# A change to a kernel

A Trainium2 kernel in Tile. Each change is traced through the code before it is run; then its result is given, and at the end why.

## The inputs

From the reference program:

~~~python
D_MODEL = 2048
BATCH = 1
SEQ = 256
DEPTH = 1
DEC_BATCH = 8
DEC_SEQ = 8
PAST_LEN = 2048
PAGE_SIZE = 128
RET_WIDTH = D_MODEL // 2
SGU_WIDTH = D_MODEL - RET_WIDTH
RET_HEADS = 8
RET_DK = RET_WIDTH // RET_HEADS
RET_DV = RET_WIDTH // RET_HEADS
SGU_GROUPS = 8
SGU_CH = SGU_WIDTH // SGU_GROUPS
CHUNK = 128
D_FF = 4 * D_MODEL
IN_WIDTH = 4 * RET_WIDTH + 2 * SGU_WIDTH
ROPE_THETA = 10000.0
EPS = 1e-6
kernel_name = "hybrid_retention_sgu_decoder_step"
_drawn_inputs = setup_inputs
def setup_inputs(seed: int = 0) -> dict:
    key = jax.random.key(seed)
    ks = jax.random.split(key, 24)
    f32 = jnp.float32
    nrm = lambda k, shape, s: jax.random.normal(k, shape, f32) * s
    return {
        "x_prompt": nrm(ks[0], (BATCH, SEQ, D_MODEL), 1.0),
        "x_sample": nrm(ks[1], (DEC_BATCH, DEC_SEQ, D_MODEL), 1.0),
        "state_ret": nrm(ks[2], (DEPTH, DEC_BATCH, RET_HEADS, RET_DK, RET_DV), 0.1),
        "c_prompt": nrm(ks[3], (BATCH, D_MODEL), 1.0),
        "c_sample": nrm(ks[4], (DEC_BATCH, D_MODEL), 1.0),
        "w_ada": nrm(ks[5], (DEPTH, D_MODEL, 6 * D_MODEL), D_MODEL ** -0.5),
        "b_ada": nrm(ks[6], (DEPTH, 6 * D_MODEL), 0.02),
        "g_pre_mix": 1.0 + nrm(ks[7], (DEPTH, D_MODEL), 0.02),
        "g_post_mix": 1.0 + nrm(ks[8], (DEPTH, D_MODEL), 0.02),
        "g_pre_ffn": 1.0 + nrm(ks[9], (DEPTH, D_MODEL), 0.02),
        "g_post_ffn": 1.0 + nrm(ks[10], (DEPTH, D_MODEL), 0.02),
        "w_in": nrm(ks[11], (DEPTH, D_MODEL, IN_WIDTH), D_MODEL ** -0.5),
        "w_s": nrm(ks[12], (DEPTH, SGU_GROUPS, CHUNK, CHUNK), 0.5 * CHUNK ** -0.5),
        "b_s": 1.0 + nrm(ks[13], (DEPTH, SGU_GROUPS, CHUNK), 0.02),
        "ln_g": 1.0 + nrm(ks[14], (DEPTH, SGU_WIDTH), 0.02),
        "ln_b": nrm(ks[15], (DEPTH, SGU_WIDTH), 0.02),
        "w_o": nrm(ks[16], (DEPTH, RET_WIDTH + SGU_WIDTH, D_MODEL), (RET_WIDTH + SGU_WIDTH) ** -0.5),
        "w_ff1": nrm(ks[17], (DEPTH, D_MODEL, D_FF), D_MODEL ** -0.5),
        "w_ff2": nrm(ks[18], (DEPTH, D_FF, D_MODEL), D_FF ** -0.5),
    }
def setup_inputs(seed=0):
    import zlib
    import numpy as np
    out = dict(_drawn_inputs(seed))
    spreads = {}
    factors = {'g_post_mix': 15.0,
     'g_pre_ffn': 54.34,
     'g_post_ffn': 81.103,
     'b_s': 61.833,
     'ln_g': 24.243,
     'ln_b': 23.996}
    for name, (base, spread) in spreads.items():
        noise = np.random.default_rng([zlib.crc32(name.encode()), seed]).standard_normal(out[name].shape)
        drawn = base * np.exp(spread * noise) if base else spread * noise
        out[name] = __import__('jax').numpy.asarray(drawn.astype(out[name].dtype))
    for name, factor in factors.items():
        out[name] = (out[name] * factor).astype(out[name].dtype)
    return out
~~~

## The kernel

This version passes the check below.

~~~python
import math
from contextlib import ExitStack
import numpy as np
import concourse.bass as bass
from concourse import mybir
from concourse._compat import with_exitstack
F32 = mybir.dt.float32
F32R = mybir.dt.float32r
AF = mybir.ActivationFunctionType
ALU = mybir.AluOpType
P = 128
D = 2048
KB = D // P
TP = 256
NB = 8
NS = 8
TS = NB * NS
T = TP + TS
H = 8
DK = 128
PAST = 2048
FF = 4 * D
NC_FF = 4
EPS = 1e-6
NSLOT = 104
NRAW = 4
NHALF = 3
EXTRA_LAST = 16
EXTRA_G = 1
EXTRA_O = 1
EXTRA_MID = 2
GATE_AT = 14
WL_POOL = 2
NPOOL = 4
CHUNKS = [1, 1, 2, 4, 8]
N_ORDER = [40 + i for i in range(8)]
for _h in range(8):
    N_ORDER += [_h, 8 + _h, 16 + _h]
U_ORDER = [32 + i for i in range(8)]
U_EARLY = True
if U_EARLY:
    N_ORDER += U_ORDER
    G_ORDER = [24 + i for i in range(8)]
else:
    G_ORDER = U_ORDER + [24 + i for i in range(8)]
ZT = len(N_ORDER)
def _per_piece(ci):
    return 8 if ci == 0 else 16 // CHUNKS[ci]
def _w_in_pieces():
    out, k0 = [], 0
    for ci, kc in enumerate(CHUNKS):
        nt = _per_piece(ci)
        for q in range(0, ZT, nt):
            out.append((list(range(k0, k0 + kc)), N_ORDER[q : q + nt]))
        k0 += kc
    return out + [(list(range(KB)), [t]) for t in G_ORDER]
def _ada_groups():
    pre, k0 = [], 0
    for kc in CHUNKS:
        if kc == 1:
            pre.append([KB + k0, k0])
        else:
            pre += [[KB + k, KB + k + 1, k, k + 1] for k in range(k0, k0 + kc, 2)]
        k0 += kc
    gt1 = [[2 * KB + 4 * q + j for j in range(4)] for q in range(4)]
    ffn = [[4 * KB + k, 4 * KB + k + 1, 3 * KB + k, 3 * KB + k + 1] for k in range(0, KB, 2)]
    gt2 = [[5 * KB + 4 * q + j for j in range(4)] for q in range(4)]
    return pre, gt1, ffn, gt2
@with_exitstack
def hybrid_step(ctx: ExitStack, tc, A, O):
    nc = tc.nc
    slots = ctx.enter_context(tc.tile_pool(name="slots", bufs=NSLOT))
    wp = ctx.enter_context(tc.tile_pool(name="wp", bufs=2))
    cp = ctx.enter_context(tc.tile_pool(name="cp", bufs=1))
    tp = ctx.enter_context(tc.tile_pool(name="tp", bufs=4))
    ps_acc = ctx.enter_context(tc.tile_pool(name="ps_acc", bufs=4, space=bass.MemoryType.PSUM))
    ps_ada = ctx.enter_context(tc.tile_pool(name="ps_ada", bufs=1, space=bass.MemoryType.PSUM))
    ps_sm = ctx.enter_context(tc.tile_pool(name="ps_sm", bufs=3, space=bass.MemoryType.PSUM))
    uid = [0]
    def nm(s):
        uid[0] += 1
        return f"{s}_{uid[0]}"
    def slot(s="z", dt=F32, shape=(P, T)):
        return slots.tile(list(shape), dt, tag="slot", name=nm(s))
    def small(s="sm"):
        return ps_sm.tile([P, 512], F32, tag="sm", name=nm(s))
    V, S, G, PE = nc.vector, nc.scalar, nc.gpsimd, nc.tensor
    ROT, LNB = V, G
    def tt(out, a, b, op, eng=None):
        (eng or V).tensor_tensor(out=out, in0=a, in1=b, op=op)
    def sam(t):
        return t[:, TP:T].rearrange("p (b s) -> p b s", b=NB)
    def smod(m, f):
        return m[:, f, 1:9].unsqueeze(2).broadcast_to([P, NB, NS])
    eps = cp.tile([P, 1], F32, name="eps")
    V.memset(eps, EPS)
    cT = cp.tile([P, KB, 9], F32, name="cT")
    S.dma_start(cT, A["c"])
    csil = cp.tile([P, KB, 32], F32, name="csil")
    V.memset(csil, 0.0)
    S.activation(csil[:, :, 0:9], cT, AF.Silu)
    warm = cp.tile([P, 1], F32, name="warm")
    S.activation(warm, csil[:, 0, 0:1], AF.Abs_reciprocal_sqrt, bias=eps)
    vec = cp.tile([P, 160], F32, name="vec")
    S.dma_start(vec, A["vec"])
    cst = cp.tile([P, A["cst"].shape[1]], F32, name="cst")
    S.dma_start(cst, A["cst"])
    ident = cst[:, 0:128]
    ones = cst[:, 128:256]
    sel = cst[:, 384:416]
    sdec = cst[:, 272:288]
    crs = cst[:, 288:352].rearrange("p (h s) -> p h s", h=H)
    bm = cst[:, 352:384].rearrange("p (q b) -> p q b", q=4)
    bada = vec[:, 0:96]
    gvec = [vec[:, 96 + 16 * i : 112 + 16 * i] for i in range(4)]
    b1 = cp.tile([P, 96], F32, name="b1")
    V.tensor_scalar_add(b1, bada, 1.0)
    A1, SH1, G1, A2, SH2, G2 = [
        cp.tile([P, KB, 9], F32, name=n) for n in ("A1", "SH1", "G1", "A2", "SH2", "G2")
    ]
    mods = [SH1, A1, G1, SH2, A2, G2]
    def rsqrt_(out, var, n):
        y, a = [slot("rq") if n == T else tp.tile([P, n], F32, tag=f"rq{n}", name=nm("rq")) for _ in range(2)]
        S.activation(y, var, AF.Abs_reciprocal_sqrt, bias=eps)
        V.scalar_tensor_tensor(out=a, in0=y, scalar=-0.5, in1=y, op0=ALU.mult, op1=ALU.mult)
        V.scalar_tensor_tensor(out=a, in0=var, scalar=EPS, in1=a, op0=ALU.add, op1=ALU.mult)
        V.scalar_tensor_tensor(out=out, in0=a, scalar=1.5, in1=y, op0=ALU.add, op1=ALU.mult)
    def mean_part(pm, q, first, last):
        PE.matmul(pm[:, :T], ones, q, start=first, stop=last)
    def mean_rsqrt(parts, pm=None):
        if pm is None:
            pm = small("pm")
            for i, q in enumerate(parts):
                mean_part(pm, q, i == 0, i == len(parts) - 1)
        r = slot("r")
        rsqrt_(r, pm[:, :T], T)
        return r
    ada_piece = [0]
    def ada_group(feats):
        ncol = P * len(feats)
        nk = 2048 // ncol
        acc = None
        for pc in range(KB // nk):
            w = wp.tile([P, 2048], F32, tag="raw", bufs=NRAW, name=nm("adaw"))
            nc.sync.dma_start(w, A["w_ada"][ada_piece[0]])
            ada_piece[0] += 1
            if acc is None:
                acc = ps_ada.tile([P, 512], F32, tag="ada", name=nm("ada"))
            for k in range(nk):
                kb = pc * nk + k
                j = kb % 4
                PE.matmul(
                    acc[32 * j : 32 * j + 32, :ncol],
                    csil[:, kb, :],
                    w[:, k * ncol : (k + 1) * ncol],
                    start=kb < 4,
                    stop=kb >= KB - 4,
                    tile_position=(0, 32 * j),
                )
            if pc == KB // nk - 1:
                nf = len(feats)
                part = wp.tile([P, 512], F32, tag="part", name=nm("part"))
                V.transpose(part[:, :ncol], acc[:, :ncol])
                pv = part[:, :ncol].rearrange("p (i q r) -> p i q r", i=nf, q=4)
                pt = small("adaT")
                for q in range(4):
                    PE.matmul(pt[32 * q : 32 * q + 32, : 9 * nf], sel, pv[:, :, q, 0:9], start=True, stop=True, tile_position=(0, 32 * q))
                for i, f in enumerate(feats):
                    six, kb = f // KB, f % KB
                    src = pt[:, 9 * i : 9 * i + 9]
                    dst = mods[six][:, kb, :]
                    if six in (0, 3):
                        V.tensor_scalar(dst, src, bada[:, f : f + 1], None, op0=ALU.add)
                    else:
                        sc = (b1 if six in (1, 4) else bada)[:, f : f + 1]
                        gi = {1: 0, 2: 1, 4: 2, 5: 3}[six]
                        V.tensor_scalar(dst, src, sc, gvec[gi][:, kb : kb + 1], op0=ALU.add, op1=ALU.mult)
            yield
    def ada_seq(groups):
        for g in groups:
            yield from ada_group(g)
    def steps(it, n):
        for _ in range(n):
            next(it, None)
    def load_w(src, ncol=KB, eng=None):
        w = wp.tile([P, 2048], F32, tag="raw", bufs=NRAW, name=nm("raw"))
        nc.sync.dma_start(w[:, : P * ncol], src)
        blocks = []
        for c0 in range(0, ncol, 8):
            n = P * min(8, ncol - c0)
            wh = wp.tile([P, 1024], F32R, tag="wh", bufs=NHALF, name=nm("wh"))
            wl = wp.tile([P, 1024], F32R, tag="wl", bufs=NHALF, name=nm("wl"))
            r = w[:, P * c0 : P * c0 + n]
            S.copy(wh[:, :n], r)
            tt(wl[:, :n], r, wh[:, :n].bitcast(F32), ALU.subtract, eng)
            for i in range(0, n, P):
                blocks.append((wh[:, i : i + P], wl[:, i : i + P]))
        return blocks
    def mm3(acc, w, a, start, stop):
        wh, wl = w
        ah, al = a
        PE.matmul(acc[:, :T], wh, ah, start=start, stop=False)
        PE.matmul(acc[:, :T], wh, al, start=False, stop=False)
        PE.matmul(acc[:, :T], wl, ah, start=False, stop=stop)
    def new_acc():
        return ps_acc.tile([P, 512], F32, tag="acc", name=nm("acc"))
    def split(src, eng=None):
        hi, lo = slot("hi", F32R), slot("lo", F32R)
        S.copy(hi, src)
        tt(lo, src, hi.bitcast(F32), ALU.subtract, eng)
        return hi, lo
    def modulate(xt, r, Am, Sm, f, eng=None):
        t = slot("mt")
        V.scalar_tensor_tensor(out=t[:, :TP], in0=xt[:, :TP], scalar=Am[:, f, 0:1], in1=r[:, :TP], op0=ALU.mult, op1=ALU.mult)
        eng = eng or G
        tt(t[:, TP:], xt[:, TP:], r[:, TP:], ALU.mult, eng)
        tt(sam(t), sam(t), smod(Am, f), ALU.mult, eng)
        tt(sam(t), sam(t), smod(Sm, f), ALU.add, eng)
        hi, lo = slot("hi", F32R), slot("lo", F32R)
        S.activation(hi[:, :TP], t[:, :TP], AF.Identity, bias=Sm[:, f, 0:1])
        S.copy(hi[:, TP:], t[:, TP:])
        hb = hi.bitcast(F32)
        V.scalar_tensor_tensor(out=lo[:, :TP], in0=t[:, :TP], scalar=Sm[:, f, 0:1], in1=hb[:, :TP], op0=ALU.add, op1=ALU.subtract)
        tt(lo[:, TP:], t[:, TP:], hb[:, TP:], ALU.subtract)
        return hi, lo
    k0s = [sum(CHUNKS[:i]) for i in range(len(CHUNKS))]
    g_pre, g_gt1, g_ffn, g_gt2 = _ada_groups()
    ada_a, ada_b = ada_seq(g_pre), ada_seq(g_gt1 + g_ffn)
    ada_c = ada_seq(g_gt2)
    x = [slot("x") for _ in range(KB)]
    for i in range(KB):
        (G if i % 3 == 2 else nc.sync).dma_start(x[i], A["x"][i])
    sqx = []
    for i in range(KB):
        sq = slot("sq")
        if i % 2 == 0:
            S.activation(sq, x[i], AF.Square)
            sqx.append(sq)
        else:
            tt(sq, x[i], x[i], ALU.mult)
            tt(sqx[-1], sqx[-1], sq, ALU.add)
            if i % 4 == 3:
                tt(sqx[-2], sqx[-2], sqx[-1], ALU.add)
                sqx.pop()
    r1 = mean_rsqrt(sqx)
    steps(ada_a, 2 * CHUNKS[0])
    gateT = [None] * 8
    rope = {}
    sg = {}
    def sgu_loads():
        def ld(n, cols, src, rows=P):
            t = slot(n)
            nc.sync.dma_start(t[:rows, :cols], src)
            return t
        sg["lng"] = [ld("lng", 256, A["ln_g"][j].partition_broadcast(P)) for j in range(4)]
        sg["lnb"] = [ld("lnb", 256, A["ln_b"][j].partition_broadcast(P)) for j in range(4)]
        sg["tri"] = ld("tri", 192, A["tri"])
        sg["ws"] = [ld("ws", 256, A["w_s"][j]) for j in range(4)]
        sg["wss"] = [ld("wss", 256, A["w_ss"][j], TS) for j in range(2)]
        sg["bs"] = [ld("bs", 256, A["b_s"][j].partition_broadcast(P)) for j in range(4)]
        for n in ("cos", "sin"):
            rope[n] = ld(n, T, A[n])
    def sgu(vs):
        lng, lnb, tri = sg["lng"], sg["lnb"], sg["tri"]
        for j in range(4):
            w = sg["ws"][j][:, :256].rearrange("p (g t) -> p g t", g=2)
            tt(w, w, tri[:, :P].unsqueeze(1).broadcast_to([P, 2, P]), ALU.mult, G)
        for j in range(2):
            w = sg["wss"][j][:TS, :256].rearrange("p (g t) -> p g t", g=4)
            tt(w, w, tri[:TS, P : P + TS].unsqueeze(1).broadcast_to([TS, 4, TS]), ALU.mult, G)
        for j in range(8):
            S.activation(vs[j], vs[j], AF.Gelu_apprx_tanh)
        rows = [P, P, TS]
        gv = [[slot("gv") for _ in range(4)] for _ in range(3)]
        st = [tp.tile([P, 4, 6], F32, tag="st", name=nm("st")) for _ in range(3)]
        mv = cp.tile([P, 3, 2], F32, name="sgu_mv")
        V.memset(mv, 1.0)
        rs = cp.tile([P, 3], F32, name="sgu_rs")
        for t in range(3):
            n = rows[t]
            for j in range(4):
                pt = small("gvT")
                for e in range(2):
                    PE.transpose(pt[:n, P * e : P * (e + 1)], vs[2 * j + e][:, P * t : P * t + n], ident)
                S.copy(gv[t][j][:n, :256], pt[:n, :256])
                V.bn_stats(st[t][:n, j, :], gv[t][j][:n, :256])
            V.bn_aggr(mv[:n, t, :], st[t][:n])
        rsqrt_(rs, mv[:, :, 1], 3)
        for t in (2, 0, 1):
            n = rows[t]
            for j in range(4):
                g = gv[t][j][:n, :256]
                V.tensor_scalar(g, g, mv[:n, t, 0:1], rs[:n, t : t + 1], op0=ALU.subtract, op1=ALU.mult)
                tt(g, g, lng[j][:n, :256], ALU.mult, G)
                tt(g, g, lnb[j][:n, :256], ALU.add, LNB)
                if t == 2:
                    nc.sync.dma_start(O["v"][j], g)
        sg["gv"] = gv
    def sgu_gate():
        gv = sg.pop("gv")
        for j in range(4):
            ws, wss, bs = sg["ws"][j], sg["wss"][j // 2], sg["bs"][j]
            for e in range(2):
                pg = small("gate")
                cs = slice(P * e, P * (e + 1))
                for t in range(2):
                    PE.matmul(pg[:, P * t : P * (t + 1)], gv[t][j][:, cs], ws[:, cs], start=True, stop=True)
                PE.matmul(pg[:, TP:T], gv[2][j][:TS, cs], wss[:TS, TS * (2 * (j % 2) + e) : TS * (2 * (j % 2) + e + 1)], start=True, stop=True)
                gt = slot("gate")
                tt(gt[:, :TP].rearrange("p (c t) -> p c t", c=2), pg[:, :TP].rearrange("p (c t) -> p c t", c=2),
                   bs[:, cs].unsqueeze(1).broadcast_to([P, 2, P]), ALU.add)
                tt(sam(gt), pg[:, TP:T].rearrange("p (b s) -> p b s", b=NB),
                   bs[:, P * e : P * e + NS].unsqueeze(1).broadcast_to([P, NB, NS]), ALU.add)
                gateT[2 * j + e] = gt
    def rot(q):
        sw = slot("sw")
        S.copy(sw[0:64, :], q[64:128, :])
        S.copy(sw[64:128, :], q[0:64, :])
        tt(q, q, rope["cos"], ALU.mult)
        tt(sw, sw, rope["sin"], ALU.mult, ROT)
        tt(q, q, sw, ALU.add)
    oT = [None] * 8
    q_pad = [cp.tile([P, 272], F32, name=f"q_pad{i}") for i in range(2)]
    s_pad = [cp.tile([P, P], F32, name=f"s_pad{i}") for i in range(2)]
    for t in q_pad + s_pad:
        G.memset(t, 0.0)
    def ijs(a):
        return a.rearrange("p (i j s) -> p i j s", i=2, j=4)
    def rows_ijs(a):
        return a.rearrange("p (j c) -> p j c", j=4)[:, :, 0:16].rearrange("p j (i s) -> p i j s", i=2)
    def ret_pair(qkv, pr, o, mv):
        kts, vts = slot("kts"), slot("vts")
        outp = slot("stp")
        os_ = slot("os")
        s0s, qs = [], []
        for e in range(2):
            h = 2 * pr + e
            q, k, v = qkv[e]
            rot(q)
            rot(k)
            s0 = [slot("s0") for _ in range(4)]
            for i in range(4):
                nc.sync.dma_start(s0[i][:, :256], A["s0"][h, i])
            dm = slot("dm")
            nc.sync.dma_start(dm, A["dmask"][h])
            rw = slice(64 * e, 64 * e + 64)
            c0 = TP if e == 0 else TP - 64
            nr = 64 if e == 0 else 128
            pv = small("pv")
            for t in range(2):
                PE.transpose(pv[:, P * t : P * (t + 1)], v[:, P * t : P * (t + 1)], ident)
            PE.transpose(pv[:nr, 256:384], v[:, c0:T], ident)
            vt = slot("vt")
            V.tensor_copy(vt[:, :256], pv[:, :256])
            V.tensor_copy(vts[rw, :128], pv[rw, 256:384])
            pk = small("pk")
            for t in range(2):
                PE.transpose(pk[:, P * t : P * (t + 1)], k[:, P * t : P * (t + 1)], ident)
            PE.transpose(pk[:nr, 256:384], k[:, c0:T], ident)
            kt = slot("kt")
            for t in range(2):
                S.activation(kt[:, P * t : P * (t + 1)], pk[:, P * t : P * (t + 1)], AF.Copy, scale=sdec[:, 2 * h + t : 2 * h + t + 1])
            S.copy(kts[rw, :128], pk[rw, 256:384])
            sc = small("sc")
            PE.matmul(sc[:, 0:256], k[:, 0:128], q[:, 0:256], start=True, stop=True)
            PE.matmul(sc[:, 256:384], k[:, 128:256], q[:, 128:256], start=True, stop=True)
            PE.matmul(sc[:nr, 384:448], k[:, c0:T], q[:, TP:T], start=True, stop=True)
            sT, sT1, sp = slot("sT"), slot("sT1"), s_pad[pr % 2]
            tt(sT[:, :256], sc[:, :256], dm[:, :256], ALU.mult)
            tt(sT1[:, :128], sc[:, 256:384], dm[:, :128], ALU.mult)
            tt(rows_ijs(sp[rw, :]), ijs(sc[rw, 384:448]), ijs(dm[rw, TP:T]), ALU.mult)
            qp = q_pad[e]
            tt(qp[:].rearrange("p (i r) -> p i r", i=2)[:, :, 0:128].rearrange("p i (j c) -> p i j c", j=4)[:, :, :, 0:8],
               ijs(q[:, TP:T]), crs[:, h, :].unsqueeze(1).unsqueeze(1).broadcast_to([P, 2, 4, NS]), ALU.mult)
            po = small("po")
            PE.matmul(po[:, 0:128], sT[:, 0:128], vt[:, 0:128], start=True, stop=True)
            PE.matmul(po[:, 128:256], sT[:, 128:256], vt[:, 0:128], start=True, stop=False)
            PE.matmul(po[:, 128:256], sT1[:, 0:128], vt[:, 128:256], start=False, stop=True)
            PE.matmul(po[:, 256:384], sp[rw, :], vts[rw, :128], start=True, stop=False)
            for i in range(2):
                for j in range(4):
                    b = 4 * i + j
                    PE.matmul(po[32 * j : 32 * j + 32, 256:384], qp[:, 128 * i + 32 * j : 128 * i + 32 * j + 32],
                              s0[b // 2][:, P * (b % 2) : P * (b % 2) + P], start=False, stop=i == 1, tile_position=(0, 32 * j))
            pp = small("pp")
            for t in range(2):
                PE.matmul(pp[:, :P], kt[:, P * t : P * (t + 1)], vt[:, P * t : P * (t + 1)], start=t == 0, stop=t == 1)
            S.copy(outp[:, P * e : P * (e + 1)], pp[:, :P])
            o[h] = slot("o")
            S.copy(o[h][:, :256], po[:, :256])
            S.copy(os_[:, P * e : P * (e + 1)], po[:, 256:384])
            s6 = tp.tile([P, 3, 6], F32, tag="st6", name=nm("st6"))
            m_ = mv[:, h % 4]
            for t in range(2):
                V.bn_stats(s6[:, t, :], o[h][:, P * t : P * (t + 1)])
                V.bn_aggr(m_[:, t, :], s6[:, t, :])
            V.bn_stats(s6[:, 2, :], os_[:, P * e : P * (e + 1)])
            V.bn_aggr(m_[:, 2, :], s6[:, 2, :])
            s0s.append(s0)
        nc.sync.dma_start(O["sp"][pr], outp[:, :256])
        for i in range(4):
            ve = slot("ve")
            tt(ve[:, :256].rearrange("p (b e) -> p b e", b=2), vts[:, :128].unsqueeze(1).broadcast_to([P, 2, P]),
               bm[:, pr, 2 * i : 2 * i + 2].unsqueeze(2).broadcast_to([P, 2, P]), ALU.mult, G)
            pns = [small("pn") for _ in range(2)]
            for e in range(2):
                rw = slice(64 * e, 64 * e + 64)
                PE.matmul(pns[e][:, :256], kts[rw, :128], ve[rw, :256], start=True, stop=True)
            for e in range(2):
                h = 2 * pr + e
                g8 = float((1.0 - 2.0 ** (-5.0 - h)) ** NS)
                sb = s0s[e][i][:, :256]
                V.scalar_tensor_tensor(out=sb, in0=sb, scalar=g8, in1=pns[e][:, :256], op0=ALU.mult, op1=ALU.add)
                nc.sync.dma_start(O["ss"][h, i], sb)
        return os_
    def ret_norm(hs, o, oss, mv):
        rs = tp.tile([P, 12], F32, tag="rs12", name=nm("rs12"))
        rsqrt_(rs, mv[:].rearrange("p h t c -> p (h t) c")[:, :, 1], 12)
        for h in hs:
            os_ = oss[(h % 4) // 2]
            pt = small("oT")
            for t in range(3):
                src = o[h][:, P * t : P * (t + 1)] if t < 2 else os_[:, P * (h % 2) : P * (h % 2) + P]
                i = 3 * (h % 4) + t
                V.tensor_scalar(src, src, mv[:, h % 4, t, 0:1], rs[:, i : i + 1], op0=ALU.subtract, op1=ALU.mult)
                PE.transpose(pt[:, P * t : P * (t + 1)], src, ident)
            ot = slot("oT")
            S.copy(ot[:, :TP], pt[:, :TP])
            V.tensor_copy(ijs(ot[:, TP:]), rows_ijs(pt[:, 256:384]))
            oT[h] = ot
    z = {}
    hx = []
    pend = {"o": {}, "oss": [], "mv": None}
    mix = [None] * KB
    def mix_u(j, src):
        a = slot("act")
        S.activation(a, src, AF.Gelu_apprx_tanh)
        tt(a, a, gateT[j], ALU.mult)
        mix[8 + j] = split(a)
    def mix_g(j, src):
        a = slot("act")
        S.activation(a, src, AF.Silu)
        tt(a, a, oT[j], ALU.mult)
        mix[j] = split(a)
    def after_tile(ti):
        if ti == 7:
            sgu([z.pop(t) for t in N_ORDER[:8]])
        elif ti == GATE_AT:
            sgu_gate()
        elif ti >= 32:
            mix_u(ti - 32, z.pop(N_ORDER[ti]))
        elif ti > 7 and (ti - 8) % 6 == 5:
            pr = (ti - 8) // 6
            qkv = [[z.pop(c * 8 + 2 * pr + e) for c in range(3)] for e in range(2)]
            if pr % 2 == 0:
                pend["o"], pend["oss"] = {}, []
                pend["mv"] = tp.tile([P, 4, 3, 2], F32, tag="mv", bufs=2, name=nm("mv"))
            pend["oss"].append(ret_pair(qkv, pr, pend["o"], pend["mv"]))
            if pr % 2 == 1:
                ret_norm([2 * pr - 2, 2 * pr - 1, 2 * pr, 2 * pr + 1], pend["o"], pend["oss"], pend["mv"])
    pieces = _w_in_pieces()
    offs = [0]
    for ks, ts_ in pieces:
        offs.append(offs[-1] + P * P * len(ks) * len(ts_))
    def w_in_piece(i):
        ks, ts_ = pieces[i]
        n = len(ks) * len(ts_)
        return load_w(A["w_in"][offs[i] : offs[i + 1]].rearrange("(p c) -> p c", p=P), n, G if i < WL_POOL else V)
    piece = 0
    for ci, kc in enumerate(CHUNKS):
        k0 = k0s[ci]
        last = ci == len(CHUNKS) - 1
        for k in range(k0, k0 + kc):
            hx.append(modulate(x[k], r1, A1, SH1, k, V if ci == 0 else G))
        if last:
            sgu_loads()
        nt = _per_piece(ci)
        npc = -(-ZT // nt)
        extra = 2 * CHUNKS[ci + 1] if not last else EXTRA_LAST
        done = 0
        for g in range(npc):
            w = w_in_piece(piece)
            piece += 1
            want = extra * (g + 1) // npc
            steps(ada_b if last else ada_a, want - done)
            done = want
            for t in range(min(nt, ZT - g * nt)):
                ti = g * nt + t
                f = N_ORDER[ti]
                acc = new_acc()
                for k in range(kc):
                    mm3(acc, w[t * kc + k], hx[k0 + k], k == 0, k == kc - 1)
                if ci == 0:
                    z[f] = slot("z")
                    if ti % 3 == 2:
                        V.tensor_copy(z[f], acc[:, :T])
                    else:
                        S.copy(z[f], acc[:, :T])
                elif kc <= 2 and ti % 2 == 0:
                    tmp = slot("zt")
                    S.copy(tmp, acc[:, :T])
                    tt(z[f], z[f], tmp, ALU.add, G)
                else:
                    tt(z[f], z[f], acc[:, :T], ALU.add)
                if last:
                    after_tile(ti)
    for gi, f in enumerate(G_ORDER):
        w = w_in_piece(piece)
        piece += 1
        steps(ada_b, EXTRA_G)
        acc = new_acc()
        for k in range(KB):
            mm3(acc, w[k], hx[k], k == 0, k == KB - 1)
        (mix_u if f >= 32 else mix_g)(f % 8, acc[:, :T])
    def project(name, base, n, act, order, first4, extra, done):
        m = 0
        while m < n:
            if m == 0 and first4:
                accs = [new_acc() for _ in range(4)]
                for pc in range(4):
                    w = load_w(A[name][base + pc])
                    extra()
                    for kk in range(4):
                        k = order[4 * pc + kk]
                        for i in range(4):
                            mm3(accs[i], w[4 * kk + i], act[k], pc == 0 and kk == 0, pc == 3 and kk == 3)
                for i in range(4):
                    done(i, accs[i])
                m = 4
                continue
            w = load_w(A[name][base + m])
            extra()
            acc = new_acc()
            for i in range(KB):
                k = order[i]
                mm3(acc, w[k], act[k], i == 0, i == KB - 1)
            done(m, acc)
            m += 1
    xs = [None] * KB
    gm = [None] * KB
    sums = {}
    def add_sq(key, src, final):
        sq = slot("sq")
        S.activation(sq, src, AF.Square)
        if key not in sums:
            sums[key] = [sq]
        elif final:
            sums[key].append(sq)
        else:
            tt(sums[key][0], sums[key][0], sq, ALU.add, G)
    def scale_by(src, Gm, f):
        t = slot("gm")
        V.tensor_scalar(t[:, :TP], src[:, :TP], Gm[:, f, 0:1], None, op0=ALU.mult)
        tt(sam(t), src[:, TP:T].rearrange("p (b s) -> p b s", b=NB), smod(Gm, f), ALU.mult)
        return t
    def done_o(m, acc):
        add_sq("m", acc[:, :T], m == KB - 1)
        gm[m] = scale_by(acc, G1, m)
        xs[m] = slot("x")
        nc.sync.dma_start(xs[m], A["x"][m])
    ks_o = list(range(8, 16)) + list(range(8))
    nat = list(range(KB))
    project("w_o", 0, KB, mix, ks_o, True, lambda: steps(ada_b, EXTRA_O), done_o)
    w0 = load_w(A["w_ff1"][0])
    rm = mean_rsqrt(sums["m"])
    x1 = xs
    pm1 = small("pm")
    for f in list(range(KB - NPOOL, KB)) + list(range(KB - NPOOL)):
        e = V if f < KB - NPOOL else G
        tt(gm[f], gm[f], rm, ALU.mult, e)
        tt(xs[f], xs[f], gm[f], ALU.add, e)
        if e is G:
            tt(gm[f], x1[f], x1[f], ALU.mult, G)
        else:
            S.activation(gm[f], x1[f], AF.Square)
            if f % 4 == 3:
                steps(ada_b, 1)
    for f in range(KB):
        mean_part(pm1, gm[f], f == 0, f == KB - 1)
    r2 = mean_rsqrt(None, pm1)
    steps(ada_b, EXTRA_MID)
    h2 = [modulate(x1[f], r2, A2, SH2, f) for f in range(8)]
    facc = [None] * KB
    for c in range(NC_FF):
        act = [None] * KB
        def done_1(m, acc):
            rl, a = slot("rl"), slot("a")
            S.activation(rl, acc[:, :T], AF.Relu)
            tt(a, rl, rl, ALU.mult, G)
            act[m] = split(a)
        if c == 0:
            part = [None] * KB
            for i in range(8):
                if i < 2:
                    w = load_w(A["w_ff1"][i]) if i else w0
                    if i == 0:
                        accs = [new_acc() for _ in range(4)]
                    for kk in range(4):
                        for t in range(4):
                            mm3(accs[t], w[4 * kk + t], h2[4 * i + kk], i == 0 and kk == 0, i == 1 and kk == 3)
                    done = [(t, accs[t]) for t in range(4)] if i == 1 else []
                else:
                    w = load_w(A["w_ff1"][i])
                    done = []
                    for t in range(2):
                        acc = new_acc()
                        for k in range(8):
                            mm3(acc, w[8 * t + k], h2[k], k == 0, k == 7)
                        done.append((2 * i + t, acc))
                steps(ada_b, 2)
                for m, acc in done:
                    part[m] = slot("fp")
                    S.copy(part[m], acc[:, :T])
            steps(ada_b, 100)
            h2 += [modulate(x1[f], r2, A2, SH2, f) for f in range(8, KB)]
            for i in range(8):
                w = load_w(A["w_ff1"][8 + i])
                for t in range(2):
                    m = 2 * i + t
                    acc = new_acc()
                    for k in range(8):
                        mm3(acc, w[8 * t + k], h2[8 + k], k == 0, k == 7)
                    tt(part[m], part[m], acc[:, :T], ALU.add)
                    done_1(m, part[m])
        else:
            project("w_ff1", 16 * c, KB, h2, nat, False, lambda: steps(ada_c, 1) if c < 3 else None, done_1)
        def done_2(m, acc):
            if c == 0:
                facc[m] = slot("f")
                S.copy(facc[m], acc[:, :T])
                return
            tt(facc[m], facc[m], acc[:, :T], ALU.add)
            if c == NC_FF - 1:
                add_sq("f", facc[m], m == KB - 1)
                facc[m] = scale_by(facc[m], G2, m)
        project("w_ff2", 16 * c, KB, act, nat, False, lambda: None, done_2)
    rf = mean_rsqrt(sums["f"])
    for f in range(KB):
        e = G if f % 3 == 2 else V
        tt(facc[f], facc[f], rf, ALU.mult, e)
        tt(facc[f], facc[f], x1[f], ALU.add, e)
        nc.sync.dma_start(O["y"][f], facc[f])
def _consts():
    f4 = np.float32
    inv = f4(1.0) / (10000.0 ** (np.arange(0, DK, 2) / DK)).astype(f4)
    pos = np.concatenate([np.arange(TP), np.tile(PAST + np.arange(NS), NB)]).astype(f4)
    ang = (inv[:, None] * pos[None, :]).astype(f4)
    cos = np.concatenate([np.cos(ang)] * 2, 0).astype(f4)
    sin = np.concatenate([-np.sin(ang), np.sin(ang)], 0).astype(f4)
    gam = 1.0 - 2.0 ** (-5.0 - np.arange(H, dtype=np.float64))
    sc = DK ** -0.5
    dm = np.zeros((H, P, T))
    m, n = np.arange(P)[:, None], np.arange(TP)[None, :]
    sb, ss = np.divmod(np.arange(TS), NS)
    same = (sb[:, None] == sb[None, :]) & (ss[None, :] >= ss[:, None])
    for h in range(H):
        dm[h, :, :TP] = np.where(n >= m, gam[h] ** np.maximum(n - m, 0), 0.0) * sc
        blk = np.where(same, gam[h] ** np.maximum(ss[None, :] - ss[:, None], 0), 0.0) * sc
        dm[h, :TS, TP:] = blk
        dm[h, TS:, TP:] = blk
    cst = np.zeros((P, 416))
    cst[:, 0:128] = np.eye(P)
    cst[:, 128:256] = 1.0 / D
    cst[:, 384:416] = np.tile(np.eye(32), (4, 1))
    for h in range(H):
        for t in range(2):
            cst[:, 272 + 2 * h + t] = gam[h] ** (TP - 1 - (P * t + np.arange(P))) * sc
        cst[:, 288 + 8 * h : 296 + 8 * h] = gam[h] ** (np.arange(NS) + 1.0)
    for pr in range(4):
        for b in range(NB):
            for e in range(2):
                col = np.where(sb == b, gam[2 * pr + e] ** (NS - 1.0 - ss), 0.0) * sc
                cst[64 * e : 64 * e + 64, 352 + 8 * pr + b] = col
    tri = np.zeros((P, 192))
    tri[:, :P] = np.arange(P)[None, :] >= np.arange(P)[:, None]
    tri[:TS, P:] = same
    return {"cos": cos, "sin": sin, "dmask": dm.astype(f4), "cst": cst.astype(f4), "tri": tri.astype(f4)}
def _layout(i):
    g = {k: np.asarray(v) for k, v in i.items()}
    f = np.ascontiguousarray
    r = _consts()
    x = np.concatenate([g["x_prompt"].reshape(TP, D), g["x_sample"].reshape(TS, D)], 0)
    r["x"] = f(x.T).reshape(KB, P, T)
    c = np.concatenate([g["c_prompt"].reshape(1, D), g["c_sample"].reshape(NB, D)], 0)
    r["c"] = f(c.T.reshape(KB, P, 9).transpose(1, 0, 2))
    vecs = [g["b_ada"], g["g_pre_mix"], g["g_post_mix"], g["g_pre_ffn"], g["g_post_ffn"]]
    r["vec"] = f(np.concatenate([v.reshape(-1, P) for v in vecs], 0).T)
    r["ln_g"] = f(g["ln_g"].reshape(4, 256))
    r["ln_b"] = f(g["ln_b"].reshape(4, 256))
    ws = g["w_s"][0]
    r["w_s"] = f(ws.transpose(2, 0, 1).reshape(P, 4, 256).transpose(1, 0, 2))
    wss = np.tile(ws[:, :NS, :NS].transpose(2, 0, 1), (NB, 1, NB))
    r["w_ss"] = f(wss.reshape(TS, 2, 256).transpose(1, 0, 2))
    r["b_s"] = f(g["b_s"].reshape(4, 256))
    s0 = g["state_ret"][0].reshape(4, 2, H, DK, DK)
    r["s0"] = f(s0.transpose(2, 0, 3, 1, 4).reshape(H, 4, P, 256))
    wa = g["w_ada"][0].reshape(KB, P, 96, P)
    out = []
    for gr in sum(_ada_groups(), []):
        nk = 16 // len(gr)
        blk = wa[:, :, gr, :].reshape(KB // nk, nk, P, len(gr) * P)
        out.append(blk.transpose(0, 2, 1, 3).reshape(KB // nk, P, 2048))
    r["w_ada"] = f(np.concatenate(out, 0))
    wi = g["w_in"][0].reshape(KB, P, 48, P)
    out = []
    for ks, ts_ in _w_in_pieces():
        out.append(wi[ks][:, :, ts_, :].transpose(1, 2, 0, 3).reshape(-1))
    r["w_in"] = f(np.concatenate(out, 0))
    def full(w, order, first4):
        k, n = w.shape
        w4 = w.reshape(KB, P, n // P, P)
        out = w4.transpose(2, 1, 0, 3).reshape(n // P, P, 2048).copy()
        if first4:
            for pc in range(4):
                ks = order[4 * pc : 4 * pc + 4]
                out[pc] = w4[ks][:, :, :4, :].transpose(1, 0, 2, 3).reshape(P, 2048)
        return out
    nat = list(range(KB))
    r["w_o"] = f(full(g["w_o"][0], list(range(8, 16)) + list(range(8)), True))
    w1 = full(g["w_ff1"][0], nat, False)
    w4 = g["w_ff1"][0].reshape(2, 8, P, FF // P, P)
    for i in range(2):
        w1[i] = w4[0, 4 * i : 4 * i + 4, :, :4, :].transpose(1, 0, 2, 3).reshape(P, 2048)
    for hf in range(2):
        for i in range(2 if hf == 0 else 0, 8):
            w1[8 * hf + i] = w4[hf, :, :, 2 * i : 2 * i + 2, :].transpose(1, 2, 0, 3).reshape(P, 2048)
    r["w_ff1"] = f(w1)
    w2 = g["w_ff2"][0]
    r["w_ff2"] = f(np.concatenate([full(w2[D * c : D * (c + 1)], nat, False) for c in range(NC_FF)], 0))
    return r
_OUTS = {
    "y": (KB, P, T),
    "sp": (4, P, 256),
    "ss": (H, 4, P, 256),
    "v": (4, TS, 256),
}
def kernel(**inputs):
    import concourse.bacc as _bacc
    import concourse.tile as _tile
    from concourse.bass_utils import run_bass_kernel_spmd as _run
    nc = _bacc.Bacc("TRN2", target_bir_lowering=False, num_devices=1)
    arrays, A, O = {}, {}, {}
    for name, a in _layout(inputs).items():
        arrays[f"in_{name}_dram"] = a
        A[name] = nc.dram_tensor(f"in_{name}_dram", a.shape, mybir.dt.from_np(a.dtype), kind="ExternalInput").ap()
    for name, shape in _OUTS.items():
        O[name] = nc.dram_tensor(f"out_{name}_dram", shape, F32, kind="ExternalOutput").ap()
    with _tile.TileContext(nc) as tc:
        hybrid_step(tc, A, O)
    r = _run(nc, [arrays], core_ids=[0])
    o = {k: np.asarray(r.results[0][f"out_{k}_dram"]) for k in _OUTS}
    y = o["y"].reshape(D, T).T
    yp = np.ascontiguousarray(y[:TP]).reshape(1, TP, D)
    ys = np.ascontiguousarray(y[TP:]).reshape(NB, NS, D)
    sp = o["sp"].reshape(4, P, 2, P).transpose(0, 2, 1, 3).reshape(1, 1, H, DK, DK)
    ss = o["ss"].reshape(H, 4, P, 2, P).transpose(1, 3, 0, 2, 4).reshape(1, NB, H, DK, DK)
    v = o["v"].transpose(1, 0, 2).reshape(1, NB, NS, 1024)
    return yp, ys, np.ascontiguousarray(sp), np.ascontiguousarray(ss), np.ascontiguousarray(v)
~~~

## The check

Each version is built for the chip and then run in the instruction-level simulator with its race detector on. The run must end, and the outputs must be finite and agree with the reference within bounds. A version can fail by a data race, a semaphore race, a deadlock, NaN or inf, wrong values, a read of memory that it has not written, or a refusal by the build. The simulator fills memory that was never written with NaN and refuses most reads of bytes that still belong to an earlier tile. Tile gives a tile its slot at its first write; tiles of one tag take their slots in the order in which the code first writes them, while other ready work may be reordered; a deadlock over slots is found when the kernel is built.

## Change 1, to the kernel above

~~~diff
--- before.py
+++ after.py
@@ -22,13 +22,12 @@
 FF = 4 * D
 NC_FF = 4
 EPS = 1e-6
-NSLOT = 104
+NSLOT = 97
 NRAW = 4
 NHALF = 3
-EXTRA_LAST = 16
+EXTRA_LAST = 14
 EXTRA_G = 1
 EXTRA_O = 1
-EXTRA_MID = 2
 GATE_AT = 14
 WL_POOL = 2
 NPOOL = 4
@@ -512,13 +511,13 @@
         for k in range(KB):
             mm3(acc, w[k], hx[k], k == 0, k == KB - 1)
         (mix_u if f >= 32 else mix_g)(f % 8, acc[:, :T])
-    def project(name, base, n, act, order, first4, extra, done):
+    def project(name, base, n, act, order, first4, extra, done, w0=None):
         m = 0
         while m < n:
             if m == 0 and first4:
                 accs = [new_acc() for _ in range(4)]
                 for pc in range(4):
-                    w = load_w(A[name][base + pc])
+                    w = w0 if w0 and pc == 0 else load_w(A[name][base + pc])
                     extra()
                     for kk in range(4):
                         k = order[4 * pc + kk]
@@ -578,8 +577,8 @@
     for f in range(KB):
         mean_part(pm1, gm[f], f == 0, f == KB - 1)
     r2 = mean_rsqrt(None, pm1)
-    steps(ada_b, EXTRA_MID)
-    h2 = [modulate(x1[f], r2, A2, SH2, f) for f in range(8)]
+    steps(ada_b, 100)
+    h2 = [modulate(x1[f], r2, A2, SH2, f) for f in range(KB)]
     facc = [None] * KB
     for c in range(NC_FF):
         act = [None] * KB
@@ -588,42 +587,7 @@
             S.activation(rl, acc[:, :T], AF.Relu)
             tt(a, rl, rl, ALU.mult, G)
             act[m] = split(a)
-        if c == 0:
-            part = [None] * KB
-            for i in range(8):
-                if i < 2:
-                    w = load_w(A["w_ff1"][i]) if i else w0
-                    if i == 0:
-                        accs = [new_acc() for _ in range(4)]
-                    for kk in range(4):
-                        for t in range(4):
-                            mm3(accs[t], w[4 * kk + t], h2[4 * i + kk], i == 0 and kk == 0, i == 1 and kk == 3)
-                    done = [(t, accs[t]) for t in range(4)] if i == 1 else []
-                else:
-                    w = load_w(A["w_ff1"][i])
-                    done = []
-                    for t in range(2):
-                        acc = new_acc()
-                        for k in range(8):
-                            mm3(acc, w[8 * t + k], h2[k], k == 0, k == 7)
-                        done.append((2 * i + t, acc))
-                steps(ada_b, 2)
-                for m, acc in done:
-                    part[m] = slot("fp")
-                    S.copy(part[m], acc[:, :T])
-            steps(ada_b, 100)
-            h2 += [modulate(x1[f], r2, A2, SH2, f) for f in range(8, KB)]
-            for i in range(8):
-                w = load_w(A["w_ff1"][8 + i])
-                for t in range(2):
-                    m = 2 * i + t
-                    acc = new_acc()
-                    for k in range(8):
-                        mm3(acc, w[8 * t + k], h2[8 + k], k == 0, k == 7)
-                    tt(part[m], part[m], acc[:, :T], ALU.add)
-                    done_1(m, part[m])
-        else:
-            project("w_ff1", 16 * c, KB, h2, nat, False, lambda: steps(ada_c, 1) if c < 3 else None, done_1)
+        project("w_ff1", 16 * c, KB, h2, nat, c == 0, lambda: steps(ada_c, 1) if c < 2 else None, done_1, w0 if c == 0 else None)
         def done_2(m, acc):
             if c == 0:
                 facc[m] = slot("f")
@@ -717,14 +681,7 @@
         return out
     nat = list(range(KB))
     r["w_o"] = f(full(g["w_o"][0], list(range(8, 16)) + list(range(8)), True))
-    w1 = full(g["w_ff1"][0], nat, False)
-    w4 = g["w_ff1"][0].reshape(2, 8, P, FF // P, P)
-    for i in range(2):
-        w1[i] = w4[0, 4 * i : 4 * i + 4, :, :4, :].transpose(1, 0, 2, 3).reshape(P, 2048)
-    for hf in range(2):
-        for i in range(2 if hf == 0 else 0, 8):
-            w1[8 * hf + i] = w4[hf, :, :, 2 * i : 2 * i + 2, :].transpose(1, 2, 0, 3).reshape(P, 2048)
-    r["w_ff1"] = f(w1)
+    r["w_ff1"] = f(full(g["w_ff1"][0], nat, True))
     w2 = g["w_ff2"][0]
     r["w_ff2"] = f(np.concatenate([full(w2[D * c : D * (c + 1)], nat, False) for c in range(NC_FF)], 0))
     return r
~~~

### Trace

1. The hunks, in order.
- `NSLOT` goes 104 to 97: the `slots` pool, tag "slot", one tile [128, 320] fp32, 1,280 B per partition.
- `EXTRA_LAST` goes 16 to 14: fewer `ada_b` pieces in the last w_in chunk. `EXTRA_MID` goes.
- `project` gains `w0`, used for piece 0 of the `first4` form.
- After `r2`: `steps(ada_b, 100)`, then all 16 `modulate` calls for `h2`.
- The c == 0 branch (tiles "fp", two halves of K) is replaced by `project(..., c == 0, ..., w0)`; `ada_c` is stepped for c < 2.
- Host: `w_ff1` is laid out by `full(..., nat, True)`.

2. Do the host layout and the new loop agree? `full` writes `out[pc] = w4[ks][:, :, :4, :].transpose(1, 0, 2, 3)`, so column block 4*kk + i holds K block 4*pc + kk and output tile i. `project` reads `w[4 * kk + i]` with `act[k]`, k = order[4*pc + kk]. Piece 0 gives K blocks 0..3, piece 3 gives 12..15. Tiles 4..15 use `out[m]` with 16 K blocks, natural order. Bases 16*c for c ≥ 1 are untouched. The start flag is set at pc 0, kk 0 and the stop flag at pc 3, kk 3, each accumulator in its own tile. The layout closes.

3. `w0` is loaded before `rm` and holds two of the three "wh" and two of the three "wl" buffers until pc = 0. Between those points the ada pieces take "raw", "part", "ada" and "sm" only. No "wh" write intervenes, so the hold blocks nothing.

4. Are the modulation vectors written before they are read? `ada_b` has 4 + 8 groups of 4 pieces, 48 in all. It advances 14 in the last chunk, 8 over `G_ORDER` (22), 16 in w_o (38), and 3 at f = 3, 7, 11 (41); the 100 steps drain it. G1 needs the first 16, reached at the second G tile, before `done_o`. A2 and SH2 are complete before `h2`. `ada_c` has 16 pieces, and project at c = 0 calls `extra` 4 + 12 = 16 times, so G2 is ready long before c = 3. `ada_piece` still counts in stream order, a, b, c. This closes.

5. PSUM: 4 + 1 + 3 one-bank tiles make 8 banks. `accs` takes the four "acc" slots, and `done(i, accs[i])` reads each before the next group needs one. The removed branch carries no explicit wait; dependencies are tracked per tile. SBUF shrinks by 7 × 1,280 B.

6. Does 97 hold in the FFN? At c = 1, m = 15: `x1` 16, `h2` 32, `facc` 16, `act` 30, total 94. Then `rl` 95 and `a` 96; `rl` dies, so 95; `hi` 96, `lo` 97. The count fits exactly.

7. Does 97 hold earlier? Take the last w_in chunk after `modulate` of k = 15. `ZT` = 8 + 24 + 8 = 40 tiles of `z`, all partial sums still to be added to. `hx` holds 16 × 2 = 32, all read again by `G_ORDER`. All of `x` and `r1` are dead. That is 72. `sgu_loads` adds lng 4, lnb 4, tri 1, ws 4, wss 2, bs 4, cos and sin 2: 21, hence 93.

8. At ti = 7 `sgu` runs. The mask products end `tri`, leaving 92. Gelu is in place on the eight `vs`. The `gv` loop then writes in order t = 0, 1, 2:
- t = 0, j = 0..3: 93, 94, 95, 96.
- t = 1, j = 0: 97.
- t = 1, j = 1: a 98th tile. With 104 slots this fits, and the rest of t = 1 reaches 100.

9. Can anything among the 97 be released without that 98th tile? Each candidate:
- `vs[0]` and `vs[1]` end with the transposes of t = 2, j = 0. Those write a PSUM tile, not a slot, so they might run ahead. The tile is `small("gvT")`, tag "sm", with `bufs=3`. The tiles for (1,1), (1,2), (1,3) are first written before it, and each is freed only by `S.copy(gv[t][j][:n, :256], pt[:n, :256])`, which needs the blocked slots. Three buffers are full, so the t = 2 transposes cannot start.
- `gv`, `lng`, `lnb` end in the normalisation, which needs `rs`, hence `mv` for all three t.
- `ws`, `wss`, `bs` end in `sgu_gate`, which reads normalised `gv` and writes new slots.
- `cos`, `sin` end in the last pair's `rot`, whose `sw` is a later slot.
- The other 32 `z` end in `ret_pair` or `mix_u`, which need later slots. Their adds from `acc` can run ahead but free no slot.
- `hx` ends with the eighth G tile. Each G accumulator is drained into a new "act" slot, and four "acc" buffers stop the run at the fourth.
No release is reachable, so the 98th first write waits on copies that wait on it.

10. Is there an ordering that avoids it, since ready work may move? Tiles of tag "slot" and tag "sm" are first written in code order, so neither queue can be overtaken. Tiles 1 to 97 are needed by instructions behind the block.

11. A second place, in brief: `ret_pair` at ti = 13, before the gate at 14. After e = 0: z 29, hx 32, gv 12, ws/wss/bs 10, cos and sin 2, kts, vts, outp, os 4, s0 4, o 1, total 94. For e = 1, even if q, k and v are all released early (91), s0 4, dm, vt and kt bring it to 98. `kt` has no slot either, so this spot is short by one independently.

12. Weighing: layout, modulation order, PSUM and the FFN slot count hold. The slot count in the unchanged SGU code does not: 98 are required before any release and 97 exist, on every schedule. A cycle over slots at `gv[1][1]`, found when the kernel is built, is the forecast; numerical results should not be reached.

Verdict before the run: it deadlocks (chance of passing: 8 in 100).

### Result

The version deadlocked.

~~~text
DeadlockException: Deadlock detected!
Tile gv_544_2609 (needed by I-2651, InstTensorCopy from kernel.py::284) is waiting for a slot of tag 'slot' of pool 'slots' (bufs=97); all of that tag's slots are held by bs_502_2317, bs_503_2319, bs_504_2321, bs_505_2323, cos_506_2325, gv_539_2604, gv_540_2605, gv_541_2606, gv_542_2607, gv_543_2608, hi_146_539, hi_229_852, hi_232_863, hi_334_1356, hi_337_1367, hi_340_1378, hi_343_1389, hi_43_228, hi_464_2204, hi_467_2215, hi_470_2226, hi_473_2237, hi_476_2248, hi_479_2259, hi_482_2270, hi_485_2281, lnb_491_2295, lnb_492_2297, lnb_493_2299, lnb_494_2301, lng_487_2287, lng_488_2289, lng_489_229 [cut]
Tile gvT_562_2664 (needed by I-2665, InstMatmult from kernel.py::283) is waiting for a slot of tag 'sm' of pool 'ps_sm' (bufs=3); all of that tag's slots are held by gvT_559_2648, gvT_560_2653, gvT_561_2658.
Tile part_934_4569 (needed by I-4570, InstStreamTranspose from kernel.py::162) is waiting for a slot of tag 'part' of pool 'wp' (bufs=2); all of that tag's slots are held by part_582_2815, part_763_3713.
Tile ada_950_4658 (needed by I-4659, InstMatmult from kernel.py::151) is waiting for a slot of tag 'ada' of pool 'ps_ada' (bufs=1); all of that tag's slots are held by ada_773_3788.
Tile raw_995_4966 (needed by I-4967, InstDMACopy from kernel.py::186) is waiting for a slot of tag 'raw' of pool 'wp' (bufs=4); all of that tag's slots are held by adaw_949_4656, adaw_964_4739, adaw_978_4821, adaw_988_4893.
If the tiles on a line above must be live at the same time, raise bufs= for their tag or give some of them another tag.
  line 705, in kernel: with _tile.TileContext(nc) as tc:
~~~

## Trying a fix

Steps 8 and 9 found it: `gv_544_2609` is `gv[1][1]`, refused a 98th "slot" under `bufs=97`; `gvT_559_2648`, `gvT_560_2653` and `gvT_561_2658` hold "sm", so `gvT_562_2664` waits too. The holder list is cut. `NSLOT = 97` set it off; the unchanged code needs the old count.

~~~diff
--- before.py
+++ after.py
@@ -23,5 +23,5 @@
 NC_FF = 4
 EPS = 1e-6
-NSLOT = 97
+NSLOT = 104
 NRAW = 4
 NHALF = 3
~~~

With 104 slots, `gv` reaches its 100 tiles at t = 1, so the copies run and t = 2 can release `vs`. Everything that takes a slot up to `r2` is as in the passing kernel, `ret_pair` included. The rewritten FFN peaks at 97. SBUF returns to the passing kernel's total. What remains untried is the new FFN path: its w_ff1 layout, the held `w0` and the ada order, all of which close on recount. Chance of passing: 93 in 100.

The patched version passed the check.

The run confirms that the whole change builds and agrees with 104 slots; the patched version was not run on a chip. The patch cures the shortage and gives up the saving of seven slots. It also covers the count of 98 in step 11. "needs the old count" is not proven: no number between 97 and 104 was run. In "`gv` reaches its 100 tiles", 100 counts all live slots; eight are `gv`.

## Why change 1 failed

The deciding rule is in the check's text: tiles of one tag are first written in code order, and a cycle over slots stops the build. Before the change `NSLOT = 104` protected these lines: the 92 slots live after the masks plus all 12 `gv` tiles make exactly 104, so no release is needed while `gv` is written.

On a chip. The build stops while the instructions are being ordered, so no program exists and nothing reaches a chip.

The trace in hindsight. The forecast was right, and steps 8 and 9 decided it.

Two clauses of step 9 are false. The `gv` tiles do not end in the normalisation, which rewrites them in place. Their last readers are the matmuls of `sgu_gate`, and step 11 counts them as still live. They are held longer than the clause says, so the conclusion of step 9 stands. Nor did "acc" stop the G tiles: the messages have no line for that tag. `raw_995_4966` waits because four `adaw` tiles of the blocked ada groups hold all of "raw", so the stop comes earlier and `hx` stays held all the same.

Step 11's second shortage, `kt` as the 98th tile in the first `ret_pair`, recounts correctly but was never reached with 97 slots. Its "short by one" is too low for that spot: `sT` comes next as a 99th, and `kt` cannot be released before it, because `pp` is first written after `po`, whose first matmul reads `sT`. The patched version passes that place with 104.

Steps 2 and 4, on the layout and the modulation order, agree with the passing run. The FFN count of 97 in step 6 was run only with 104 slots, so the run does not test that 97 would be exactly enough there.

To carry over. When a change lowers the slot count of a shared tag, count the live tiles at every peak, unchanged code included, not only in the phase that was rewritten. At each peak check whether the instruction that would free a slot itself waits for a buffer of another tag, as the t = 2 transposes did here.
